# A change to a kernel

A Trainium2 kernel in Tile for eight cores. Each change is traced through the code before it is run; then its result is given, and at the end why.

## The inputs

From the reference program:

~~~python
D_MODEL = 1024
BATCH = 1
SEQ = 1024
DEPTH = 1
EPS = 1e-6
POOL_WINDOWS = (2, 4, 8, 16)
N_POOL_GROUPS = len(POOL_WINDOWS)
POOL_WIDTH = D_MODEL // 2
POOL_GC = POOL_WIDTH // N_POOL_GROUPS
HEAD_DIM = 64
N_Q_HEADS = (D_MODEL // 2) // HEAD_DIM
N_KV_HEADS = 2
GROUP = N_Q_HEADS // N_KV_HEADS
ATTN_WIDTH = N_Q_HEADS * HEAD_DIM
KV_WIDTH = N_KV_HEADS * HEAD_DIM
WINDOW = 128
BLOCK = 128
NEG_INF = -1e30
ROPE_THETA = 500000.0
ROT_DIM = HEAD_DIM // 4
N_BRANCHES = 2
GATE_WIDTH = N_BRANCHES * D_MODEL
IN_SPLITS = (POOL_WIDTH, POOL_WIDTH + ATTN_WIDTH, POOL_WIDTH + ATTN_WIDTH + KV_WIDTH,
             POOL_WIDTH + ATTN_WIDTH + 2 * KV_WIDTH)
IN_WIDTH = POOL_WIDTH + ATTN_WIDTH + 2 * KV_WIDTH + GATE_WIDTH
D_FF = 4 * D_MODEL
kernel_name = "hybrid_pool_swa_sink_gated_block"
_drawn_inputs = setup_float32
def setup_float32(seed: int = 0) -> dict:
    key = jax.random.key(0)
    ks = jax.random.split(key, 16)
    nrm = jax.random.normal
    f32 = jnp.float32
    def gain(k):
        return 1.0 + 0.1 * nrm(k, (DEPTH, D_MODEL), f32)
    return {
        "x": nrm(ks[0], (BATCH, SEQ, D_MODEL), f32),
        "g_mix_pre": gain(ks[1]),
        "w_in": nrm(ks[2], (DEPTH, D_MODEL, IN_WIDTH), f32) * D_MODEL ** -0.5,
        "b_in": 0.02 * nrm(ks[3], (DEPTH, IN_WIDTH), f32),
        "w_pool": nrm(ks[4], (DEPTH, N_POOL_GROUPS, POOL_GC, POOL_GC), f32) * POOL_GC ** -0.5,
        "pool_scale": 1.0 + 0.1 * nrm(ks[5], (DEPTH, POOL_WIDTH), f32),
        "attn_sinks": 0.5 * nrm(ks[6], (DEPTH, N_Q_HEADS), f32),
        "w_branch_pool": nrm(ks[7], (DEPTH, POOL_WIDTH, D_MODEL), f32) * POOL_WIDTH ** -0.5,
        "w_branch_attn": nrm(ks[8], (DEPTH, ATTN_WIDTH, D_MODEL), f32) * ATTN_WIDTH ** -0.5,
        "w_out": nrm(ks[9], (DEPTH, D_MODEL, D_MODEL), f32) * D_MODEL ** -0.5,
        "g_mix_post": gain(ks[10]),
        "g_mlp_pre": gain(ks[11]),
        "w_up": nrm(ks[12], (DEPTH, D_MODEL, D_FF), f32) * D_MODEL ** -0.5,
        "w_down": nrm(ks[13], (DEPTH, D_FF, D_MODEL), f32) * D_FF ** -0.5,
        "g_mlp_post": gain(ks[14]),
    }
def setup_float32(seed=0):
    import zlib
    import numpy as np
    out = dict(_drawn_inputs(seed))
    spreads = {}
    factors = {'b_in': 3.3, 'attn_sinks': 8.0}
    for name, (base, spread) in spreads.items():
        noise = np.random.default_rng([zlib.crc32(name.encode()), seed]).standard_normal(out[name].shape)
        drawn = base * np.exp(spread * noise) if base else spread * noise
        out[name] = __import__('jax').numpy.asarray(drawn.astype(out[name].dtype))
    for name, factor in factors.items():
        out[name] = (out[name] * factor).astype(out[name].dtype)
    return out
def setup_inputs():
    return {k: jnp.asarray(v).astype(jnp.bfloat16) for k, v in setup_float32(0).items()}
~~~

## The kernel

This version passes the check below. Parts that the changes do not touch are left out, as marked.

~~~python
import numpy as np
import ml_dtypes
from concourse import mybir
import concourse.bass as bass
from concourse.libnrt import logical_to_physical_core_id, get_dma_mask_from_physical, PhysicalAddress
BF = mybir.dt.bfloat16
F32 = mybir.dt.float32
ALU = mybir.AluOpType
ACTF = mybir.ActivationFunctionType
D = 1024
EPS = 1e-6
NEG = -1e30
def input_shard_spec():
    return {
        "x": (None, ("core_a", "core_b", "hbm"), None),
        "w_pool": (None, "hbm", None, None),
        "pool_scale": (None, "hbm"),
        "attn_sinks": (None, "hbm"),
        "w_branch_pool": (None, None, "hbm"),
        "w_branch_attn": (None, None, "hbm"),
        "w_out": (None, "hbm", None),
        "w_up": (None, None, "hbm"),
        "w_down": (None, "hbm", None),
    }
def _tables():
    pos = np.arange(1024, dtype=np.float32)
    inv = np.float32(500000.0) ** (-np.arange(0, 16, 2, dtype=np.float32) / np.float32(16))
    ang = pos[:, None] * inv[None, :].astype(np.float32)
    c, s = np.cos(ang), np.sin(ang)
    rows = np.concatenate([c, c, -s, s], axis=1).astype(np.float32).reshape(8, 128, 32)
    rope = np.zeros((8, 128, 64), dtype=np.float32)
    q = np.arange(128)[:, None]
    k = np.arange(128)[None, :]
    tab = np.zeros((8, 128, 960), dtype=np.float32)
    src = np.arange(128)
    for core in range(8):
        tab[core, :, 128:256] = np.where(k <= q, 0.0, NEG)
        for who in range(2):
            blk = core ^ who
            rope[core, :, who * 32:who * 32 + 32] = rows[blk]
            tab[core, :, who * 256:who * 256 + 128] = np.where((k > q) & (blk > 0), 0.0, NEG)
            for g in range(2):
                w = (2, 4, 8, 16)[2 * (core % 2) + g]
                t = blk * 128 + np.arange(128)
                cnt = np.minimum(t + 1, w).astype(np.float32)
                so = blk * 128 + src
                own = ((so[:, None] <= t[None, :]) & (so[:, None] > t[None, :] - w)) / cnt[None, :]
                own = own - np.eye(128)
                sp = so - 128
                prev = ((sp[:, None] > t[None, :] - w) & (sp[:, None] >= 0)) / cnt[None, :]
                o = 384 + (who * 2 + g) * 128
                tab[core, :, o:o + 128] = own
                o = 896 + (who * 2 + g) * 16
                tab[core, :, o:o + 16] = prev[:, 0:16]
    return rope, tab.astype(ml_dtypes.bfloat16)
def _peer(arm, rank):
    lg = arm.logical - arm.logical % 8 + rank
    ph = logical_to_physical_core_id(lg, arm.node_id_4 & 1, trn_type="TRN2")
    pa = PhysicalAddress.from_phys(ph)
    return pa, get_dma_mask_from_physical(arm.pa.phys, ph)
def _first8(mask):
    bits = [e for e in range(16) if mask >> e & 1][-8:]
    return sum(1 << e for e in bits)
def kernel(tc, ins, outs):
    nc = tc.nc
    out = outs[0]
    G = [list(range(8))]
    POOL, SP, PE = mybir.EngineType.Pool, mybir.EngineType.SP, mybir.EngineType.PE
    ACT, DVE = mybir.EngineType.Activation, mybir.EngineType.DVE
    rope_np, tab_np = _tables()
    rope_d = nc.inline_tensor(rope_np, name="rope_tab")
    tab_d = nc.inline_tensor(tab_np, name="core_tab")
    id_d = nc.inline_tensor(np.eye(128).astype(ml_dtypes.bfloat16), name="ident_tab")
    with (
        tc.tile_pool(name="w", bufs=1) as wp,
        tc.tile_pool(name="a", bufs=1) as ap,
        tc.tile_pool(name="ps", bufs=8, space=bass.MemoryType.PSUM) as psp,
    ):
        def bank(dt=F32):
            n = 512 if dt == F32 else 1024
            return psp.tile([128, n], dt, name="bank", tag="bank")
        def T(name, shape, dt=BF):
            return ap.tile(shape, dt, name=name)
        def W(name, shape, dt=BF, tag=None):
            return wp.tile(shape, dt, name=name, tag=tag or name)
        issued = []
        def after(d, name, reason):
            tc.add_manual_dep(d.ins, name, mybir.DependencyInfo(mybir.DependencyClass.Sync, mybir.DependencyReason.DATA), reason=reason)
        def load(dst, src, depth=3, behind=None):
            d = nc.sync.dma_start(out=dst, in_=src)
            if len(issued) >= depth:
                after(d, issued[-depth].ins.name, "pace")
            if behind is not None:
                after(d, behind.ins.name, "behind")
            issued.append(d)
        xs = T("xs", [128, D])
        ident = T("ident", [128, 128])
# ... lines 98 to 110 left out
        pid = nc.sync.partition_id()
# ... lines 112 to 132 left out
        gpid = nc.gpsimd.partition_id()
# ... lines 134 to 137 left out
        yp = T("yp", [128, 2, 2, 128])
        ypr = T("ypr", [128, 2, 2, 128])
        ya = T("ya", [128, 2, 2, 128])
        yar = T("yar", [128, 2, 2, 128])
# ... lines 142 to 147 left out
        with (
            tc.collective(
                replica_groups=G,
                shared_outs=[prevh[:], hT[:, 1], ypr[:], yar[:], mrecv[:], x2T[:, 1], frecv[0][:], frecv[1][:], frecv[2][:]] + [t[:] for g in gat for t in g],
                sems=15,
            ) as cc,
            tc.manual_schedule(engines={PE, ACT, DVE, POOL, SP}),
        ):
            def send(arm, rank, dst, src, sem, mask_of=lambda m: m):
                pa, m = _peer(arm, rank)
                cc.remote_dma(dst, src, remote_sem=cc.sems[sem], pid=pa.pnc, routing_id=pa.rid, dma_engine_mask=mask_of(m))
            def pair_exchange(dst, src, sem):
                for arm in tc.SwitchCoreId([POOL], n=256):
                    send(arm, (arm.logical % 8) ^ 1, dst, src, sem)
                cc.wait_inc(cc.sems[sem], 16, acquire=[dst])
            def keep_warm(n, wb=None):
                wb = wb or bank()
                for _ in range(n):
                    nc.tensor.matmul(wb[:], lhsT=warm0[:, 0:128], rhs=warm0[:], start=True, stop=True)
            keep_warm(5)
            xh = T("xh", [128, D])
            junk = xh
            ss0 = T("ss0", [128, 2], F32)
            r0 = T("r0", [128, 1], F32)
            nc.scalar.activation(junk[:, 0:512], xs[:, 0:512], ACTF.Square, scale=1.0 / 32, accum_out=ss0[:, 0:1])
            nc.vector.scalar_tensor_tensor(junk[:, 512:1024], xs[:, 512:1024], 1.0 / D, xs[:, 512:1024], op0=ALU.mult, op1=ALU.mult, accum_out=ss0[:, 1:2])
            nc.vector.tensor_scalar(ss0[:, 1:2], ss0[:, 1:2], EPS, None, op0=ALU.add)
            nc.scalar.activation(r0[:], ss0[:, 0:1], ACTF.Sqrt, bias=ss0[:, 1:2])
            gb = bank(BF)
            nc.tensor.transpose(gb[:, 0:8], grow[:], ident[0:8, 0:8])
            gT = T("gT", [128, 8], F32)
            nc.vector.tensor_copy(gT[:], gb[:, 0:8])
            keep_warm(3)
            dr0 = T("dr0", [128, 128])
            nc.vector.reciprocal(r0[:], r0[:])
            nc.vector.tensor_scalar(dr0[:], ident[:], r0[:], None, op0=ALU.mult)
            nc.vector.tensor_copy(
                wkv[:].rearrange("p k (t d) -> p k t d", t=2),
                wkvf[:, :, :, bass.ds(vhb, 1), :].rearrange("p k t h d -> p k t (h d)"))
            for q4 in range(4):
                tb = bank()
                for k in range(2):
                    kk = q4 * 2 + k
                    nc.tensor.matmul(tb[:, k * 128:(k + 1) * 128], lhsT=xs[:, kk * 128:(kk + 1) * 128], rhs=dr0[:], start=True, stop=True)
                if q4 < 2:
                    nc.vector.tensor_tensor(
                        hT[:, 0, 2 * q4:2 * q4 + 2, :], tb[:, 0:256].rearrange("p (k r) -> p k r", k=2),
                        gT[:, 2 * q4:2 * q4 + 2].unsqueeze(2).to_broadcast([128, 2, 128]), op=ALU.mult)
                elif q4 == 2:
                    for k in range(2):
                        kk = q4 * 2 + k
                        nc.scalar.activation(hT[:, 0, kk, :], tb[:, k * 128:(k + 1) * 128], ACTF.Copy, scale=gT[:, kk:kk + 1])
                else:
                    hlast = nc.vector.tensor_tensor(
                        hT[:, 0, 6:8, :], tb[:, 0:256].rearrange("p (k r) -> p k r", k=2),
                        gT[:, 6:8].unsqueeze(2).to_broadcast([128, 2, 128]), op=ALU.mult)
            keep_warm(1)
            nc.scalar.activation(warm[:], one[:], ACTF.Exp)
            pair_exchange(hT[:, 1], hT[:, 0], 0)
            sink = T("sink", [128, 4])
            vecs = T("vecs", [16, 128])
            nc.gpsimd.memset(vecs[:], 0.0)
            brows = bin1[0].rearrange("(k p) -> k p", p=128)
            for t in range(2):
                nc.gpsimd.dma_start(out=vecs[8 + 4 * t:12 + 4 * t, :], in_=brows[bass.ds(ghb * 4 + 10 + 8 * t, 4), :])
            nc.gpsimd.dma_start(out=vecs[0:2, :], in_=ins["pool_scale"][0].rearrange("(k p) -> k p", p=128))
            nc.gpsimd.dma_start(out=sink[:], in_=ins["attn_sinks"][0].partition_broadcast(128))
            wg = W("wg", [128, 8, 2, 512], tag="wg")
            tab = T("tab", [128, 960])
            def load_wg(t, i, behind=None, depth=3):
                load(wg[:, :, t, 256 * i:256 * i + 256], win[:, :, bass.ds(hb * 512 + 1280 + 1024 * t + 256 * i, 256)], behind=behind, depth=depth)
            load_wg(0, 0, hlast, 12)
            load(tab[:], tab_d[:][bass.ds(pid, 1), :, :].rearrange("a p c -> p (a c)"))
            load_wg(0, 1)
            load_wg(1, 0)
            wpool = W("wpool", [128, 2, 128])
            wbp = W("wbp", [128, 4, 512], tag="wbp")
            wba = W("wba", [128, 4, 512], tag="wba")
            wo = W("wo", [128, 4, 1024])
            gpost = T("gpost", [128, D])
# ... lines 228 to 231 left out
            def load_up(i, behind=None):
                load(wup[i][:], ins["w_up"][0].rearrange("(k p) c -> p k c", p=128)[:, :, 256 * i:256 * i + 256], behind=behind)
            def load_dn(i, behind=None):
                load(wdn[i][:], ins["w_down"][0].rearrange("(k p) c -> p k c", p=128)[:, 2 * i:2 * i + 2, :], behind=behind)
            band_o = tab[:, 384:896].rearrange("p (w g r) -> p w g r", w=2, g=2)
            band_p = tab[:, 896:960].rearrange("p (w g r) -> p w g r", w=2, g=2)
            qn = T("qn", [128, 2, 6, 64])
            bb = T("bb", [128, 640])
            def proj(who):
                A, B = bank(), bank()
                for b, w, cn, o in ((A, wkv, 128, 256), (A, wq, 256, 0), (B, wu, 256, 0)):
                    for k in range(8):
                        nc.tensor.matmul(b[:, o:o + cn], lhsT=hT[:, who, k, :], rhs=w[:, k, :], start=(k == 0), stop=(k == 7))
                    if who == 0 and w is wq:
                        for o2, c0, cn2 in ((0, 256, 384), (384, 0, 256)):
                            b2 = bank()
                            nc.tensor.matmul(b2[:, 0:cn2], lhsT=e0[:], rhs=brow[:, c0:c0 + cn2], start=True, stop=True)
                            nc.scalar.copy(bb[:, o2:o2 + cn2], b2[:, 0:cn2])
                qkv = T(f"qkv{who}", [128, 384], F32)
                nc.vector.tensor_tensor(qkv[:], A[:, 0:384], bb[:, 0:384], op=ALU.add)
                src = qkv[:, 0:320].rearrange("p (h d) -> p h d", h=5)
                C16 = rope[:, who, 0:16].unsqueeze(1)
                S16 = rope[:, who, 16:32].unsqueeze(1)
                ta = T(f"ra{who}", [128, 5, 16], F32)
                tb_ = T(f"rb{who}", [128, 5, 16], F32)
                nc.scalar.copy(qn[:, who, 0:5, 16:64], src[:, :, 16:64])
                nc.scalar.copy(big[:, who, 384:448], qkv[:, 320:384])
                nc.vector.tensor_tensor(ta[:], src[:, :, 0:16], C16.to_broadcast([128, 5, 16]), op=ALU.mult)
                nc.vector.tensor_tensor(tb_[:, :, 0:8], src[:, :, 8:16], S16[:, :, 0:8].to_broadcast([128, 5, 8]), op=ALU.mult)
                nc.vector.tensor_tensor(tb_[:, :, 8:16], src[:, :, 0:8], S16[:, :, 8:16].to_broadcast([128, 5, 8]), op=ALU.mult)
                nc.vector.tensor_tensor(qn[:, who, 0:5, 0:16], ta[:], tb_[:], op=ALU.add)
                nc.vector.tensor_copy(qn[:, who, 5, :], qn[:, who, 4, :])
                nc.vector.tensor_tensor(big[:, who, 448:704], B[:, 0:256], bb[:, 384:640], op=ALU.add)
            def qk_transpose(who):
                tb = bank(BF)
                for c in range(3):
                    nc.tensor.transpose(tb[:, c * 128:(c + 1) * 128], qn[:, who, 2 * c:2 * c + 2, :].rearrange("p h d -> p (h d)"), ident[:])
                return nc.vector.tensor_copy(big[:, who, 0:384], tb[:, 0:384])
            vt = T("vt", [128, 16], F32)
            pscT = vt[:, 0:2]
            bgh = T("bgh", [128, 8], F32)
            def gates(who, t, es=range(4), b=None):
                b = b or bank()
                for e in es:
                    for k in range(8):
                        nc.tensor.matmul(b[:, e * 128:(e + 1) * 128], lhsT=wg[:, k, t, e * 128:(e + 1) * 128], rhs=hT[:, who, k, :], start=(k == 0), stop=(k == 7))
                return b
            def tanh(who, t, b):
                for e in range(4):
                    nc.scalar.activation(tho[:, who, t * 4 + e, :], b[:, e * 128:(e + 1) * 128], ACTF.Tanh, bias=bgh[:, t * 4 + e:t * 4 + e + 1], scale=0.5)
            proj(0)
            proj(1)
            svs = {}
            def masks(who):
                for j in range(2):
                    sv = bank()[:].rearrange("p (h k) -> p h k", h=2)
                    nc.tensor.matmul(sv, lhsT=ident[:], rhs=tab[:, who * 128:who * 128 + 256].unsqueeze(1).to_broadcast([128, 2, 256]), start=True, stop=False)
                    svs[who, j] = sv
            qk_transpose(0)
            masks(0)
            klast = qk_transpose(1)
            masks(1)
            vb = bank(BF)
            nc.tensor.transpose(vb[:, 0:16], vecs[:], ident[0:16, 0:16])
            nc.vector.tensor_copy(vt[:], vb[:, 0:16])
            nc.vector.tensor_scalar(bgh[:], vb[:, 8:16], 0.5, None, op0=ALU.mult)
            nsink = T("nsink", [128, 4], F32)
            nc.vector.tensor_scalar(nsink[:], sink[:], -1.0, None, op0=ALU.mult)
            for arm in tc.SwitchCoreId([POOL], n=256):
                r = arm.logical % 8
# ... lines 302 to 305 left out
            load_wg(1, 1, klast)
            load(wpool[:], ins["w_pool"][0].rearrange("g c d -> c g d"))
            for t, nm in ((wbp, "w_branch_pool"), (wba, "w_branch_attn")):
                src = ins[nm][0].rearrange("(k p) c -> p k c", p=128)
                load(t[:, 0:2, :], src[:, bass.ds(hb * 2, 2), :])
                load(t[:, 2:4, :], src[:, bass.ds(2 - hb * 2, 2), :])
            load(gpost[:], ins["g_mix_post"][0].partition_broadcast(128))
            load(gmlp[:], ins["g_mlp_pre"][0].partition_broadcast(128))
            tanh(0, 0, gates(0, 0))
            P = T("P", [128, 2, 4, 256])
            pT = T("pT", [128, 2, 4, 2, 128])
            diag = T("diag", [128, 2, 4, 128])
# ... lines 318 to 320 left out
            esk = T("esk", [128, 8], F32)
            rec = T("rec", [128, 8], F32)
            OWN = (128, 0)
            db = bank()
            dbv = db[:].rearrange("p (w g r) -> p w g r", w=2, g=2)
            dT = T("dT", [128, 2, 2, 128])
            def score(who, j):
                sv = svs[who, j]
                o, p_ = OWN[who], 128 - OWN[who]
                for i in range(2):
                    q = big[j * 64:j * 64 + 64, who, i * 128:i * 128 + 128]
                    nc.tensor.matmul(sv[:, i, o:o + 128], lhsT=q, rhs=big[j * 64:j * 64 + 64, who, 256:384], start=False, stop=False)
                    nc.tensor.matmul(sv[:, i, p_:p_ + 128], lhsT=q, rhs=prevh[j * 64:j * 64 + 64, who, 0:128], start=False, stop=(i == 1))
                hs = slice(who * 4 + j, who * 4 + j + 3, 2)
                nc.vector.tensor_reduce(mx[:, hs], sv, mybir.AxisListType.X, ALU.max)
                nc.vector.scalar_tensor_tensor(negm[:, hs], mx[:, hs], -0.125, nsink[:, j:j + 3:2], op0=ALU.mult, op1=ALU.min)
                for i in range(2):
                    h = 2 * i + j
                    w4 = who * 4 + h
                    nc.scalar.activation(P[:, who, h, :], sv[:, i, :], ACTF.Exp, bias=negm[:, w4:w4 + 1], scale=0.125, accum_out=den[:, w4:w4 + 1])
            def sink_term(who):
                hs = slice(4 * who, 4 * who + 4)
                nc.vector.tensor_tensor(esk[:, hs], negm[:, hs], nsink[:], op=ALU.subtract)
                nc.scalar.activation(esk[:, hs], esk[:, hs], ACTF.Exp)
            def normaliser(who):
                hs = slice(4 * who, 4 * who + 4)
                nc.vector.tensor_tensor(den[:, hs], den[:, hs], esk[:, hs], op=ALU.add)
                nc.vector.reciprocal(rec[:, hs], den[:, hs])
                nc.vector.tensor_tensor(
                    diag[:, who], ident[:].unsqueeze(1).to_broadcast([128, 4, 128]),
                    rec[:, hs].unsqueeze(2).to_broadcast([128, 4, 128]), op=ALU.mult)
            score(0, 0)
            score(0, 1)
# ... lines 354 to 357 left out
            for who in range(2):
                for g in range(2):
                    us = 448 + g * 128
                    nc.tensor.matmul(dbv[:, who, g, :], lhsT=big[:, who, us:us + 128], rhs=band_o[:, who, g, :], start=True, stop=False)
                    nc.tensor.matmul(dbv[:, who, g, 0:16], lhsT=prevh[:, who, us - 256:us - 128], rhs=band_p[:, who, g, :], start=False, stop=True)
            nc.vector.tensor_copy(dT[:], dbv)
            g10 = gates(1, 0)
            g11 = gates(1, 1)
            mb = bank()
            mbv = mb[:].rearrange("p (w g r) -> p w g r", w=2, g=2)
            for g in range(2):
                nc.tensor.matmul(mbv[:, :, g, :], lhsT=wpool[:, g, :], rhs=dT[:, :, g, :], start=True, stop=True)
            for g in range(2):
                ylast = nc.scalar.activation(yp[:, :, g, :], mbv[:, :, g, :], ACTF.Copy, scale=pscT[:, g:g + 1])
            normaliser(0)
            normaliser(1)
            pair_exchange(ypr[:], yp[:], 2)
            load(wo[:], ins["w_out"][0].rearrange("(k p) c -> p k c", p=128), behind=ylast)
            g01 = None
            for who in range(2):
                g01 = gates(0, 1, range(2 * who, 2 * who + 2), g01)
                for h2 in range(2):
                    tb = bank()
                    for i in range(2):
                        for c in range(2):
                            h = h2 * 2 + i
                            nc.tensor.matmul(tb[:, (i * 2 + c) * 128:(i * 2 + c + 1) * 128], lhsT=P[:, who, h, c * 128:(c + 1) * 128], rhs=diag[:, who, h, :], start=True, stop=True)
                    cp = nc.vector.tensor_copy if h2 == 0 else nc.scalar.copy
                    cp(pT[:, who, 2 * h2:2 * h2 + 2].rearrange("p h c r -> p (h c r)"), tb[:])
                if who == 0:
                    tanh(1, 0, g10)
            tanh(1, 1, g11)
            tanh(0, 1, g01)
            nc.scalar.activation(warm[:], one[:], ACTF.Sqrt)
            for who in range(2):
                ob = bank()
                obv = ob[:, 0:256].rearrange("p (c r) -> p c r", c=2)
                oc = OWN[who] // 128
                for h in range(4):
                    lo = (h % 2) * 64
                    o = obv[lo:lo + 64, h // 2, :]
                    nc.tensor.matmul(o, lhsT=prevh[:, who, 128:192], rhs=pT[:, who, h, 1 - oc, :], start=True, stop=False)
                    nc.tensor.matmul(o, lhsT=big[:, who, 384:448], rhs=pT[:, who, h, oc, :], start=False, stop=True)
                ylast = nc.vector.tensor_copy(ya[:, who], obv)
            pair_exchange(yar[:], ya[:], 3)
            for i in range(3):
                load_up(i, ylast if i == 0 else None)
            gg = T("gg", [128, D])
            xg = T("xg", [128, D])
            mg = T("mg", [128, D])
            nc.gpsimd.tensor_tensor(gg[:], gpost[:], gmlp[:], op=ALU.mult)
            nc.gpsimd.tensor_tensor(xg[:], xs[:], gmlp[:], op=ALU.mult)
            mT = T("mT", [128, 2, 4, 128])
            tp = W("tp", [128, 2, 512], F32, tag="wkvf")
            ta = W("ta", [128, 2, 512], F32, tag="wu")
            def branch(y, yr, wgt, who):
                b = bank()
                for e in range(4):
                    for k in range(4):
                        rhs = y[:, who, k, :] if k < 2 else yr[:, 1 - who, k - 2, :]
                        nc.tensor.matmul(b[:, e * 128:(e + 1) * 128], lhsT=wgt[:, k, e * 128:(e + 1) * 128], rhs=rhs, start=(k == 0), stop=(k == 3))
                return b
            def gated(dst, b, t, who, e0_, e1):
                sl = slice(e0_ * 128, e1 * 128)
                nc.vector.scalar_tensor_tensor(dst[:, who, sl], tho[:, who, t * 4 + e0_:t * 4 + e1, :].rearrange("p e r -> p (e r)"), 1.0, b[:, sl], op0=ALU.add, op1=ALU.mult)
                return sl
            for who in (1, 0):
                gated(tp, branch(yp, ypr, wbp, who), 0, who, 0, 4)
            for who in (1, 0):
                b = branch(ya, yar, wba, who)
                for e in (0, 2):
                    gated(ta, b, 1, who, e, e + 2)
                for e in (0, 2):
                    sl = slice(e * 128, e * 128 + 256)
                    nc.vector.tensor_tensor(mT[:, who, e:e + 2].rearrange("p e r -> p (e r)"), tp[:, who, sl], ta[:, who, sl], op=ALU.add)
            for hf in range(2):
                sl = slice(hf * 512, hf * 512 + 512)
                b = bank()
                for k in range(4):
                    nc.tensor.matmul(b[:], lhsT=mT[:, 1, k, :], rhs=wo[:, k, sl], start=(k == 0), stop=(k == 3))
                nc.scalar.copy(mpart[:, hf * 512:hf * 512 + 256], b[:, 0:256])
                mlast = nc.vector.tensor_copy(mpart[:, hf * 512 + 256:hf * 512 + 512], b[:, 256:512])
            for arm in tc.SwitchCoreId([POOL], n=256):
                for hf in range(2):
                    sl = slice(hf * 512, hf * 512 + 512)
                    send(arm, (arm.logical % 8) ^ 1, mrecv[:, sl], mpart[:, sl], 4 + hf)
            for hf in range(2):
                cc.wait_inc(cc.sems[4 + hf], 16, acquire=[mrecv[:, hf * 512:hf * 512 + 512]])
            COLS = ((0, 512), (512, 320), (832, 192))
            ssm = T("ssm", [128, 4], F32)
            mixs, sqs = [], []
            for ci, (c0, cn) in enumerate(COLS):
                b = bank()
                for k in range(4):
                    nc.tensor.matmul(b[:, 0:cn], lhsT=mT[:, 0, k, :], rhs=wo[:, k, c0:c0 + cn], start=(k == 0), stop=False)
                nc.tensor.matmul(b[:, 0:cn], lhsT=ident[:], rhs=mrecv[:, c0:c0 + cn], start=False, stop=True)
                mixs.append(b)
                sqs.append(nc.scalar.activation(junk[:, c0:c0 + cn], b[:, 0:cn], ACTF.Square, scale=1.0 / 32, accum_out=ssm[:, ci:ci + 1]))
            load_up(3, mlast)
            load_up(4)
            def scaled(ci):
                c0, cn = COLS[ci]
                nc.vector.tensor_tensor(mg[:, c0:c0 + cn], mixs[ci][:, 0:cn], gg[:, c0:c0 + cn], op=ALU.mult)
            r1 = T("r1", [128, 1], F32)
            dr1 = T("dr1", [128, 128])
            scaled(0)
            nc.vector.scalar_tensor_tensor(ssm[:, 3:4], ssm[:, 0:1], 4 * EPS, ssm[:, 1:2], op0=ALU.add, op1=ALU.add)
            nc.scalar.activation(r1[:], ssm[:, 2:3], ACTF.Sqrt, bias=ssm[:, 3:4])
            scaled(1)
            nc.vector.reciprocal(r1[:], r1[:])
            nc.vector.tensor_scalar(dr1[:], ident[:], r1[:], None, op0=ALU.mult)
            scaled(2)
            x2t = T("x2t", [128, D], F32)
            x2 = x2t[:]
            fpart = [T(f"fpart{i}", [128, 512 if i == 0 else 256]) for i in range(3)]
            fin = [T(f"fin{i}", [128, 256]) for i in range(4)]
            x2p = [T(f"x2p{i}", [128, 256], F32) for i in range(4)]
            xt = [bank() for _ in range(4)]
            keep_warm(5, xt[3])
            for k in range(8):
                nc.tensor.matmul(xt[k // 2][:, (k % 2) * 128:(k % 2) * 128 + 128], lhsT=xg[:, k * 128:(k + 1) * 128], rhs=ident[:], start=(k % 2 == 0), stop=False)
            for k in range(8):
                nc.tensor.matmul(xt[k // 2][:, (k % 2) * 128:(k % 2) * 128 + 128], lhsT=mg[:, k * 128:(k + 1) * 128], rhs=dr1[:], start=False, stop=(k % 2 == 1))
                if k % 2 == 1:
                    cp = nc.vector.tensor_copy if k % 4 == 1 else nc.scalar.copy
                    xlast = cp(x2T[:, 0, k - 1:k + 1, :].rearrange("p k r -> p (k r)"), xt[k // 2][:, 0:256])
            pair_exchange(x2T[:, 1], x2T[:, 0], 6)
            load_up(5, xlast)
# ... lines 486 to 512 left out
            def up(who, g):
                b = bank()
                for e in range(4):
                    w = wup[g * 2 + e // 2]
                    for k in range(8):
                        nc.tensor.matmul(b[:, e * 128:(e + 1) * 128], lhsT=w[:, k, (e % 2) * 128:(e % 2) * 128 + 128], rhs=x2T[:, who, k, :], start=(k == 0), stop=(k == 7))
                rl = rls[:, who * 4 + g, :]
                nc.scalar.activation(rl, b[:], ACTF.Relu)
                nc.vector.tensor_tensor(ffT[:, who, 4 * g:4 * g + 4, :].rearrange("p e r -> p (e r)"), rl, rl, op=ALU.mult)
            for n, (who, g) in enumerate(((0, 0), (0, 1), (0, 2), (1, 0), (0, 3), (1, 1), (1, 2), (1, 3))):
                up(who, g)
                for i, h in ((i, h) for i in range(4) for h in range(4) if n == 2 + (4 * i + h) // 3):
                    nc.scalar.copy(x2p[i][Q4[h], :], x2t[Q4[i], C4[h]])
            def down(who, bts, c0, cn, last=True, hook=None):
                bs = [bank() for _ in bts]
                for f in range(16):
                    for b, bt in zip(bs, bts):
                        for i in range(4):
                            nc.tensor.matmul(b[Q4[i], 0:cn], lhsT=ffT[:, who, f, Q4[bt]], rhs=wdn[f // 2][:, f % 2, 256 * i + c0:256 * i + c0 + cn], start=(f == 0), stop=(last and f == 15))
                    if hook and hook[0] == f:
                        hook[1](*hook[2:])
                return bs
# ... lines 535 to 538 left out
            frv = [frecv[0][:, 0:256], frecv[0][:, 256:512], frecv[1][:], frecv[2][:]]
            def square(bt, ci, src, cs):
                nc.scalar.activation(junk[:, cs], src, ACTF.Square, scale=1.0 / 32, accum_out=ssf[:, bt, ci:ci + 1])
            def gain(bt, src, cs):
                nc.vector.tensor_tensor(fg[bt][:, cs], src, gfin[:, cs], op=ALU.mult)
            def own(bt, ci, c0, cn, hook=None):
                (b,), cs = down(0, (bt,), c0, cn, hook=hook), slice(c0, c0 + cn)
                nc.vector.tensor_tensor(fg[bt][:, cs], b[:, 0:cn], frv[bt][:, cs], op=ALU.add)
                square(bt, ci, fg[bt][:, cs], cs)
                return fg[bt][:, cs], cs
            def own_pe(bt, ci, c0, cn, hook=None):
                (b,), cs = down(0, (bt,), c0, cn, last=False, hook=hook), slice(c0, c0 + cn)
                for i in range(4):
                    nc.tensor.matmul(b[Q4[i], 0:cn], lhsT=ident[:, Q4[i]], rhs=frv[bt][:, cs], start=False, stop=True)
                square(bt, ci, b[:, 0:cn], cs)
                return b[:, 0:cn], cs
            def high_low(bt, ci, acc):
                ss, hi, lo = ssf[:, bt, ci:ci + 1], hl[:, bt, 0:1], hl[:, bt, 1:2]
                nc.vector.tensor_tensor(hi, ss, acc, op=ALU.add)
                nc.vector.scalar_tensor_tensor(lo, ss, hi, acc, op0=ALU.subtract, op1=ALU.add)
            def root(bt):
                b = bank()
                for i in range(2):
                    for q in Q4:
                        nc.tensor.matmul(b[q, 0:1], lhsT=foldb[:], rhs=hl[:, bt, i:i + 1], start=(i == 0), stop=(i == 1))
                nc.scalar.activation(rf[:, bt:bt + 1], b[:, 0:1], ACTF.Sqrt)
            def final(bt):
                nc.vector.reciprocal(rf[:, bt:bt + 1], rf[:, bt:bt + 1])
                nc.vector.scalar_tensor_tensor(fin[bt][:], fg[bt], rf[:, bt:bt + 1], x2p[bt][:], op0=ALU.mult, op1=ALU.add)
            orow = out[0].rearrange("(r b q) c -> b r q c", b=4, q=32)
            def gather(bt, groups, sem):
                for arm in tc.SwitchCoreId([POOL, SP], n=256):
                    r = arm.logical % 8
                    gi = [r // 4 in g for g in groups].index(True)
                    for q, c in zip(Q4, C4):
                        send(arm, 0, gat[bt][r // 4][Q4[r % 4], c], fin[bt][q, :], sem + gi)
                    if r == 0:
                        for gi, gr in enumerate(groups):
                            inc = 4 * sum(bin(_peer(arm, 4 * j + k)[1]).count("1") for j in gr for k in range(4))
                            cc.wait_inc(cc.sems[sem + gi], inc, acquire=[gat[bt][j][:] for j in gr])
                            for j in gr:
                                nc.sync.dma_start(out=orow[bt, 4 * j:4 * j + 4], in_=gat[bt][j][:])
# ... lines 581 to 610 left out
~~~

## The check

Each version is built for the chip and then run in the instruction-level simulator with its race detector on. The run must end, and the outputs must be finite and agree with the reference within bounds. A version can fail by a data race, a semaphore race, a deadlock, NaN or inf, wrong values, a read of memory that it has not written, or a refusal by the build. The simulator fills memory that was never written with NaN and refuses most reads of bytes that still belong to an earlier tile. Tile gives a tile its slot at its first write; tiles of one tag take their slots in the order in which the code first writes them, while other ready work may be reordered; a deadlock over slots is found when the kernel is built.

## Change 1, to the kernel above

~~~diff
--- before.py
+++ after.py
@@ -29,16 +29,12 @@
     c, s = np.cos(ang), np.sin(ang)
     rows = np.concatenate([c, c, -s, s], axis=1).astype(np.float32).reshape(8, 128, 32)
     rope = np.zeros((8, 128, 64), dtype=np.float32)
-    q = np.arange(128)[:, None]
-    k = np.arange(128)[None, :]
-    tab = np.zeros((8, 128, 960), dtype=np.float32)
+    tab = np.zeros((8, 128, 576), dtype=np.float32)
     src = np.arange(128)
     for core in range(8):
-        tab[core, :, 128:256] = np.where(k <= q, 0.0, NEG)
         for who in range(2):
             blk = core ^ who
             rope[core, :, who * 32:who * 32 + 32] = rows[blk]
-            tab[core, :, who * 256:who * 256 + 128] = np.where((k > q) & (blk > 0), 0.0, NEG)
             for g in range(2):
                 w = (2, 4, 8, 16)[2 * (core % 2) + g]
                 t = blk * 128 + np.arange(128)
@@ -48,9 +44,9 @@
                 own = own - np.eye(128)
                 sp = so - 128
                 prev = ((sp[:, None] > t[None, :] - w) & (sp[:, None] >= 0)) / cnt[None, :]
-                o = 384 + (who * 2 + g) * 128
+                o = (who * 2 + g) * 128
                 tab[core, :, o:o + 128] = own
-                o = 896 + (who * 2 + g) * 16
+                o = 512 + (who * 2 + g) * 16
                 tab[core, :, o:o + 16] = prev[:, 0:16]
     return rope, tab.astype(ml_dtypes.bfloat16)
 def _peer(arm, rank):
@@ -74,11 +70,15 @@
     with (
         tc.tile_pool(name="w", bufs=1) as wp,
         tc.tile_pool(name="a", bufs=1) as ap,
-        tc.tile_pool(name="ps", bufs=8, space=bass.MemoryType.PSUM) as psp,
+        tc.tile_pool(name="ps", bufs=1, space=bass.MemoryType.PSUM) as psp,
     ):
-        def bank(dt=F32):
+        turn = []
+        def bank(dt=F32, at=None):
             n = 512 if dt == F32 else 1024
-            return psp.tile([128, n], dt, name="bank", tag="bank")
+            if at is None:
+                at = (4, 0, 2, 7, 3, 1, 5, 6)[len(turn) % 8]
+                turn.append(at)
+            return psp.tile([128, n], dt, name="bank", tag=f"bank{at}")
         def T(name, shape, dt=BF):
             return ap.tile(shape, dt, name=name)
         def W(name, shape, dt=BF, tag=None):
@@ -161,9 +161,23 @@
                     send(arm, (arm.logical % 8) ^ 1, dst, src, sem)
                 cc.wait_inc(cc.sems[sem], 16, acquire=[dst])
             def keep_warm(n, wb=None):
-                wb = wb or bank()
+                wb = wb or bank(at=0)
                 for _ in range(n):
                     nc.tensor.matmul(wb[:], lhsT=warm0[:, 0:128], rhs=warm0[:], start=True, stop=True)
+            mk = T("mk", [128, 384])
+            flag = T("flag", [128, 8], F32)
+            nc.gpsimd.memset(mk[:], 0.0)
+            nc.gpsimd.affine_select(out=mk[:, 128:256], in_=mk[:, 128:256], compare_op=ALU.is_ge, fill=NEG, base=0, pattern=[[-1, 128]], channel_multiplier=1)
+            nc.gpsimd.affine_select(out=mk[:, 256:384], in_=mk[:, 256:384], compare_op=ALU.is_gt, fill=NEG, base=0, pattern=[[1, 128]], channel_multiplier=-1)
+            nc.gpsimd.memset(flag[:], 0.0)
+            nc.gpsimd.memset(flag[:, bass.ds(gpid, 1)], NEG)
+            for who in range(2):
+                nc.gpsimd.tensor_scalar(mk[:, who * 256:who * 256 + 128], mk[:, 256:384], flag[:, who:who + 1], None, op0=ALU.add)
+            svs = {}
+            def mask(who, j):
+                sv = bank(at=4 + 2 * who + j)[:].rearrange("p (h k) -> p h k", h=2)
+                nc.tensor.matmul(sv, lhsT=ident[:], rhs=mk[:, who * 128:who * 128 + 256].unsqueeze(1).to_broadcast([128, 2, 256]), start=True, stop=False)
+                svs[who, j] = sv
             keep_warm(5)
             xh = T("xh", [128, D])
             junk = xh
@@ -173,11 +187,13 @@
             nc.vector.scalar_tensor_tensor(junk[:, 512:1024], xs[:, 512:1024], 1.0 / D, xs[:, 512:1024], op0=ALU.mult, op1=ALU.mult, accum_out=ss0[:, 1:2])
             nc.vector.tensor_scalar(ss0[:, 1:2], ss0[:, 1:2], EPS, None, op0=ALU.add)
             nc.scalar.activation(r0[:], ss0[:, 0:1], ACTF.Sqrt, bias=ss0[:, 1:2])
-            gb = bank(BF)
+            gb = bank(BF, 1)
             nc.tensor.transpose(gb[:, 0:8], grow[:], ident[0:8, 0:8])
             gT = T("gT", [128, 8], F32)
             nc.vector.tensor_copy(gT[:], gb[:, 0:8])
-            keep_warm(3)
+            mask(0, 0)
+            mask(0, 1)
+            mask(1, 0)
             dr0 = T("dr0", [128, 128])
             nc.vector.reciprocal(r0[:], r0[:])
             nc.vector.tensor_scalar(dr0[:], ident[:], r0[:], None, op0=ALU.mult)
@@ -185,7 +201,7 @@
                 wkv[:].rearrange("p k (t d) -> p k t d", t=2),
                 wkvf[:, :, :, bass.ds(vhb, 1), :].rearrange("p k t h d -> p k t (h d)"))
             for q4 in range(4):
-                tb = bank()
+                tb = bank(at=q4)
                 for k in range(2):
                     kk = q4 * 2 + k
                     nc.tensor.matmul(tb[:, k * 128:(k + 1) * 128], lhsT=xs[:, kk * 128:(kk + 1) * 128], rhs=dr0[:], start=True, stop=True)
@@ -201,7 +217,7 @@
                     hlast = nc.vector.tensor_tensor(
                         hT[:, 0, 6:8, :], tb[:, 0:256].rearrange("p (k r) -> p k r", k=2),
                         gT[:, 6:8].unsqueeze(2).to_broadcast([128, 2, 128]), op=ALU.mult)
-            keep_warm(1)
+            mask(1, 1)
             nc.scalar.activation(warm[:], one[:], ACTF.Exp)
             pair_exchange(hT[:, 1], hT[:, 0], 0)
             sink = T("sink", [128, 4])
@@ -213,13 +229,13 @@
             nc.gpsimd.dma_start(out=vecs[0:2, :], in_=ins["pool_scale"][0].rearrange("(k p) -> k p", p=128))
             nc.gpsimd.dma_start(out=sink[:], in_=ins["attn_sinks"][0].partition_broadcast(128))
             wg = W("wg", [128, 8, 2, 512], tag="wg")
-            tab = T("tab", [128, 960])
+            tab = T("tab", [128, 576])
             def load_wg(t, i, behind=None, depth=3):
                 load(wg[:, :, t, 256 * i:256 * i + 256], win[:, :, bass.ds(hb * 512 + 1280 + 1024 * t + 256 * i, 256)], behind=behind, depth=depth)
             load_wg(0, 0, hlast, 12)
-            load(tab[:], tab_d[:][bass.ds(pid, 1), :, :].rearrange("a p c -> p (a c)"))
             load_wg(0, 1)
             load_wg(1, 0)
+            load(tab[:], tab_d[:][bass.ds(pid, 1), :, :].rearrange("a p c -> p (a c)"))
             wpool = W("wpool", [128, 2, 128])
             wbp = W("wbp", [128, 4, 512], tag="wbp")
             wba = W("wba", [128, 4, 512], tag="wba")
@@ -233,18 +249,18 @@
                 load(wup[i][:], ins["w_up"][0].rearrange("(k p) c -> p k c", p=128)[:, :, 256 * i:256 * i + 256], behind=behind)
             def load_dn(i, behind=None):
                 load(wdn[i][:], ins["w_down"][0].rearrange("(k p) c -> p k c", p=128)[:, 2 * i:2 * i + 2, :], behind=behind)
-            band_o = tab[:, 384:896].rearrange("p (w g r) -> p w g r", w=2, g=2)
-            band_p = tab[:, 896:960].rearrange("p (w g r) -> p w g r", w=2, g=2)
+            band_o = tab[:, 0:512].rearrange("p (w g r) -> p w g r", w=2, g=2)
+            band_p = tab[:, 512:576].rearrange("p (w g r) -> p w g r", w=2, g=2)
             qn = T("qn", [128, 2, 6, 64])
             bb = T("bb", [128, 640])
             def proj(who):
-                A, B = bank(), bank()
+                A, B = bank(at=2 * who), bank(at=2 * who + 1)
                 for b, w, cn, o in ((A, wkv, 128, 256), (A, wq, 256, 0), (B, wu, 256, 0)):
                     for k in range(8):
                         nc.tensor.matmul(b[:, o:o + cn], lhsT=hT[:, who, k, :], rhs=w[:, k, :], start=(k == 0), stop=(k == 7))
                     if who == 0 and w is wq:
-                        for o2, c0, cn2 in ((0, 256, 384), (384, 0, 256)):
-                            b2 = bank()
+                        for o2, c0, cn2, at in ((0, 256, 384, 2), (384, 0, 256, 3)):
+                            b2 = bank(at=at)
                             nc.tensor.matmul(b2[:, 0:cn2], lhsT=e0[:], rhs=brow[:, c0:c0 + cn2], start=True, stop=True)
                             nc.scalar.copy(bb[:, o2:o2 + cn2], b2[:, 0:cn2])
                 qkv = T(f"qkv{who}", [128, 384], F32)
@@ -263,15 +279,14 @@
                 nc.vector.tensor_copy(qn[:, who, 5, :], qn[:, who, 4, :])
                 nc.vector.tensor_tensor(big[:, who, 448:704], B[:, 0:256], bb[:, 384:640], op=ALU.add)
             def qk_transpose(who):
-                tb = bank(BF)
+                tb = bank(BF, 2 * who)
                 for c in range(3):
                     nc.tensor.transpose(tb[:, c * 128:(c + 1) * 128], qn[:, who, 2 * c:2 * c + 2, :].rearrange("p h d -> p (h d)"), ident[:])
                 return nc.vector.tensor_copy(big[:, who, 0:384], tb[:, 0:384])
             vt = T("vt", [128, 16], F32)
             pscT = vt[:, 0:2]
             bgh = T("bgh", [128, 8], F32)
-            def gates(who, t, es=range(4), b=None):
-                b = b or bank()
+            def gates(who, t, b, es=range(4)):
                 for e in es:
                     for k in range(8):
                         nc.tensor.matmul(b[:, e * 128:(e + 1) * 128], lhsT=wg[:, k, t, e * 128:(e + 1) * 128], rhs=hT[:, who, k, :], start=(k == 0), stop=(k == 7))
@@ -281,20 +296,15 @@
                     nc.scalar.activation(tho[:, who, t * 4 + e, :], b[:, e * 128:(e + 1) * 128], ACTF.Tanh, bias=bgh[:, t * 4 + e:t * 4 + e + 1], scale=0.5)
             proj(0)
             proj(1)
-            svs = {}
-            def masks(who):
-                for j in range(2):
-                    sv = bank()[:].rearrange("p (h k) -> p h k", h=2)
-                    nc.tensor.matmul(sv, lhsT=ident[:], rhs=tab[:, who * 128:who * 128 + 256].unsqueeze(1).to_broadcast([128, 2, 256]), start=True, stop=False)
-                    svs[who, j] = sv
             qk_transpose(0)
-            masks(0)
+            g00 = gates(0, 0, bank(at=1), range(2))
             klast = qk_transpose(1)
-            masks(1)
-            vb = bank(BF)
+            gates(0, 0, g00, range(2, 4))
+            vb = bank(BF, 3)
             nc.tensor.transpose(vb[:, 0:16], vecs[:], ident[0:16, 0:16])
             nc.vector.tensor_copy(vt[:], vb[:, 0:16])
             nc.vector.tensor_scalar(bgh[:], vb[:, 8:16], 0.5, None, op0=ALU.mult)
+            tanh(0, 0, g00)
             nsink = T("nsink", [128, 4], F32)
             nc.vector.tensor_scalar(nsink[:], sink[:], -1.0, None, op0=ALU.mult)
             for arm in tc.SwitchCoreId([POOL], n=256):
@@ -311,7 +321,7 @@
                 load(t[:, 2:4, :], src[:, bass.ds(2 - hb * 2, 2), :])
             load(gpost[:], ins["g_mix_post"][0].partition_broadcast(128))
             load(gmlp[:], ins["g_mlp_pre"][0].partition_broadcast(128))
-            tanh(0, 0, gates(0, 0))
+            g10 = gates(1, 0, bank(at=0), range(2))
             P = T("P", [128, 2, 4, 256])
             pT = T("pT", [128, 2, 4, 2, 128])
             diag = T("diag", [128, 2, 4, 128])
@@ -321,7 +331,7 @@
             esk = T("esk", [128, 8], F32)
             rec = T("rec", [128, 8], F32)
             OWN = (128, 0)
-            db = bank()
+            db = bank(at=2)
             dbv = db[:].rearrange("p (w g r) -> p w g r", w=2, g=2)
             dT = T("dT", [128, 2, 2, 128])
             def score(who, j):
@@ -360,24 +370,24 @@
                     us = 448 + g * 128
                     nc.tensor.matmul(dbv[:, who, g, :], lhsT=big[:, who, us:us + 128], rhs=band_o[:, who, g, :], start=True, stop=False)
                     nc.tensor.matmul(dbv[:, who, g, 0:16], lhsT=prevh[:, who, us - 256:us - 128], rhs=band_p[:, who, g, :], start=False, stop=True)
+            normaliser(0)
             nc.vector.tensor_copy(dT[:], dbv)
-            g10 = gates(1, 0)
-            g11 = gates(1, 1)
-            mb = bank()
+            normaliser(1)
+            gates(1, 0, g10, range(2, 4))
+            g11 = gates(1, 1, bank(at=3))
+            mb = bank(at=1)
             mbv = mb[:].rearrange("p (w g r) -> p w g r", w=2, g=2)
             for g in range(2):
                 nc.tensor.matmul(mbv[:, :, g, :], lhsT=wpool[:, g, :], rhs=dT[:, :, g, :], start=True, stop=True)
             for g in range(2):
                 ylast = nc.scalar.activation(yp[:, :, g, :], mbv[:, :, g, :], ACTF.Copy, scale=pscT[:, g:g + 1])
-            normaliser(0)
-            normaliser(1)
             pair_exchange(ypr[:], yp[:], 2)
             load(wo[:], ins["w_out"][0].rearrange("(k p) c -> p k c", p=128), behind=ylast)
-            g01 = None
+            g01 = bank(at=4)
             for who in range(2):
-                g01 = gates(0, 1, range(2 * who, 2 * who + 2), g01)
+                gates(0, 1, g01, range(2 * who, 2 * who + 2))
                 for h2 in range(2):
-                    tb = bank()
+                    tb = bank(at=(5, 6, 7, 2)[2 * who + h2])
                     for i in range(2):
                         for c in range(2):
                             h = h2 * 2 + i
@@ -390,7 +400,7 @@
             tanh(0, 1, g01)
             nc.scalar.activation(warm[:], one[:], ACTF.Sqrt)
             for who in range(2):
-                ob = bank()
+                ob = bank(at=(1, 5)[who])
                 obv = ob[:, 0:256].rearrange("p (c r) -> p c r", c=2)
                 oc = OWN[who] // 128
                 for h in range(4):
@@ -410,8 +420,8 @@
             mT = T("mT", [128, 2, 4, 128])
             tp = W("tp", [128, 2, 512], F32, tag="wkvf")
             ta = W("ta", [128, 2, 512], F32, tag="wu")
-            def branch(y, yr, wgt, who):
-                b = bank()
+            def branch(y, yr, wgt, who, at):
+                b = bank(at=at)
                 for e in range(4):
                     for k in range(4):
                         rhs = y[:, who, k, :] if k < 2 else yr[:, 1 - who, k - 2, :]
@@ -422,9 +432,9 @@
                 nc.vector.scalar_tensor_tensor(dst[:, who, sl], tho[:, who, t * 4 + e0_:t * 4 + e1, :].rearrange("p e r -> p (e r)"), 1.0, b[:, sl], op0=ALU.add, op1=ALU.mult)
                 return sl
             for who in (1, 0):
-                gated(tp, branch(yp, ypr, wbp, who), 0, who, 0, 4)
+                gated(tp, branch(yp, ypr, wbp, who, 7 - who), 0, who, 0, 4)
             for who in (1, 0):
-                b = branch(ya, yar, wba, who)
+                b = branch(ya, yar, wba, who, 2 - 2 * who)
                 for e in (0, 2):
                     gated(ta, b, 1, who, e, e + 2)
                 for e in (0, 2):
@@ -432,7 +442,7 @@
                     nc.vector.tensor_tensor(mT[:, who, e:e + 2].rearrange("p e r -> p (e r)"), tp[:, who, sl], ta[:, who, sl], op=ALU.add)
             for hf in range(2):
                 sl = slice(hf * 512, hf * 512 + 512)
-                b = bank()
+                b = bank(at=3 + hf)
                 for k in range(4):
                     nc.tensor.matmul(b[:], lhsT=mT[:, 1, k, :], rhs=wo[:, k, sl], start=(k == 0), stop=(k == 3))
                 nc.scalar.copy(mpart[:, hf * 512:hf * 512 + 256], b[:, 0:256])
@@ -447,7 +457,7 @@
             ssm = T("ssm", [128, 4], F32)
             mixs, sqs = [], []
             for ci, (c0, cn) in enumerate(COLS):
-                b = bank()
+                b = bank(at=(1, 5, 6)[ci])
                 for k in range(4):
                     nc.tensor.matmul(b[:, 0:cn], lhsT=mT[:, 0, k, :], rhs=wo[:, k, c0:c0 + cn], start=(k == 0), stop=False)
                 nc.tensor.matmul(b[:, 0:cn], lhsT=ident[:], rhs=mrecv[:, c0:c0 + cn], start=False, stop=True)
@@ -472,7 +482,7 @@
             fpart = [T(f"fpart{i}", [128, 512 if i == 0 else 256]) for i in range(3)]
             fin = [T(f"fin{i}", [128, 256]) for i in range(4)]
             x2p = [T(f"x2p{i}", [128, 256], F32) for i in range(4)]
-            xt = [bank() for _ in range(4)]
+            xt = [bank(at=i) for i in (0, 2, 7, 3)]
             keep_warm(5, xt[3])
             for k in range(8):
                 nc.tensor.matmul(xt[k // 2][:, (k % 2) * 128:(k % 2) * 128 + 128], lhsT=xg[:, k * 128:(k + 1) * 128], rhs=ident[:], start=(k % 2 == 0), stop=False)
~~~

### Trace

1. Hunks in order.
 - `_tables`: `tab` shrinks from 960 to 576 columns; the masks go, and the bands move to 0 and 512.
 - PSUM pool: `bufs=1`, tags `bank0` to `bank7`; an unplaced `bank()` follows the rotation 4,0,2,7,3,1,5,6.
 - `keep_warm`: bank 0. New `mk` [128,384] bf16, `flag` [128,8] fp32, six or more Pool instructions, and `mask()` in banks 4 to 7.
 - `gb` to bank 1; three `keep_warm` matmuls become three masks; `tb` to bank `q4`; the last `keep_warm(1)` becomes `mask(1, 1)`.
 - The `tab` load moves behind `load_wg(1, 0)`; `band_o` and `band_p` are resliced.
 - `proj`, `qk_transpose`, `gates`, `vb`: fixed banks. `masks` is gone; gates(0,0), `tanh(0, 0, g00)` and half of g10 move earlier.
 - `db`, `mb`, `g01`, `tb`, `ob`, `branch`, wo banks, `mixs`, `xt`: fixed banks. The normalisers move around the `dT` copy.

2. Table offsets. `o = (who * 2 + g) * 128` gives 0,128,256,384, ending at 512. `o = 512 + (who * 2 + g) * 16` gives 512 to 560, ending at 576. The slices `tab[:, 0:512]` and `tab[:, 512:576]` use the same (w,g,r) order. The destination tile is also [128,576], so the DMA shapes match.

3. Does `mk` hold the old masks? `memset(mk, 0)` writes all 384 columns, so no NaN remains. Columns 128:256 keep 0 where p-k >= 0, else NEG: the old `k <= q`. Columns 256:384 keep 0 where k-p > 0: the old `k > q`. The old table also needed `blk > 0`, with `blk = core ^ who`, which is zero only when core equals who. `flag[:, bass.ds(gpid, 1)]` puts NEG in column core, and `flag[:, who:who + 1]` reads column who: NEG for core 0/who 0 and core 1/who 1, else 0. The index reaches 7 and `flag` has 8 columns.

4. In-place hazard: who=0 writes `mk[:, 0:128]` from `mk[:, 256:384]`; who=1 then rewrites 256:384 in place. Does who=0 read the altered block? No, it comes first on Pool and Tile tracks the write after the read. Every operand stays on its own partition, so each Q7 core reads only partitions it wrote. The Trainium skill's warning on consecutive Pool instructions concerns partitions written by a different core; none here, and Tile's semaphores apply besides.

5. Value check: on a blocked block the sums are -1e30 or -2e30, finite in bf16. The identity matmul adds zeros times finite values, so no NaN arises. The own-block diagonal stays unmasked, so `mx` is a real score, and exp of the masked entries is 0. `mask(0,j)` reads columns 0:256 (previous, causal), `mask(1,j)` reads 128:384 (causal, previous); `OWN = (128, 0)` agrees.

6. Legality: Pool touches only SBUF here; `flag` is a [P,1] fp32 pointer scalar. The moving operand of `mask` has 2*256 = 512 columns, one bank. `gpid` is defined on Pool before the block, and nothing in the mask build waits for PE. PE waiting for `mk` in `mask(0, 0)` therefore cannot form a cycle.

7. Do the open mask groups survive until `score`? The Trainium skill's PSUM page says a `first_mm` matmul clears bits for its whole bank in the quadrants it writes. Between the masks and score, the printed writes go to: `tb` banks 0,1,2,3; proj(0) 0,1 with `b2` 2,3; proj(1) 2,3; `qk_transpose` 0 and 2; g00 1; `vb` 3; g10 0. Banks 4 to 7 receive none, so the score matmuls with `start=False` add to the mask.

8. With one slot per tag, is each old tile's last access ahead of the new tile's first write in code order? First part:
 - bank 0: warm-up (no reader), `tb` q4=0 (hT multiply), A0 (`qkv0`), transpose 0 (copy to `big`), g10.
 - bank 1: `gb` (`gT` copy), `tb` q4=1, B0 (last DVE line of proj(0)), g00, `mb`. The readers of g00 are `tanh(0, 0, g00)`, before `mb`.
 - bank 2: `tb` q4=2 (ACT), `b2` (copy to `bb`), A1 (`qkv1`), transpose 1 (`klast`), `db`. `db` is requested early but written only at the band matmuls.
 - bank 3: `tb` q4=3, `b2`, B1, `vb` (`vt` and `bgh`), g11.
 Each reader stands before the next writer.

9. Second part.
 - bank 4: svs[0,0] is read by score(0,0) before g01; g01 is read by `tanh(0, 1, g01)` before the wo matmul hf=1.
 - bank 5: svs[0,1], then `tb` (who 0, h2 0), copied by DVE, then `ob` who=1, copied to `ya`, then mixs[1].
 - bank 6: svs[1,0], `tb` (who 0, h2 1), branch yp who=1 (7-1=6), mixs[2].
 - bank 7: svs[1,1], `tb` (who 1, h2 0), branch yp who=0, xt[2].
 - bank 2: `db` (`dT` copy), `tb` (who 1, h2 1), branch ya who=0, xt[1].
 - bank 0: g10 (`tanh(1, 0, g10)`), branch ya who=1, xt[0].
 - bank 1: `mb` (`yp`), `ob` who=0, mixs[0].
 - bank 3: g11 (`tanh(1, 1, g11)`), wo hf=0, xt[3].
 The score(1,·) calls are in left-out lines 354 to 357, ahead of all of these. No backward wait appears.

10. Split groups: g00, g10 and g01 are each filled in two parts with another bank's work between. Each e runs k=0..7 complete before the next e's start clears the bits, so completed sums are data that nobody adds to. No reader comes between the halves: the tanh calls follow the second half in every case.

11. Loads. gates(0,0) e=0,1 needs `wg` columns 0:256 of t=0, from `load_wg(0, 0, hlast, 12)`; e=2,3 needs `load_wg(0, 1)`. `load_wg(1, 1, klast)` waits for the copy after transpose 1, which on PE follows the first half of g00. Does this close a loop? The needed `wg` loads and `tab` are issued on SP before `load_wg(1, 1)`, so no. `tab` is now first read by `band_o`, long after its load, with Tile ordering it.

12. Moved tanh: needs `bgh`, written on the line before, and g00 complete on PE. `tho` must already exist; its creation is left out. The lines newly passed over are `nsink`, the core switch, the left-out lines 302 to 305, and loads, an unlikely home for that tile. ACT reaches score afterwards, and no producer of g00 waits for score.

13. Moved normalisers: `normaliser(0)` needs `den` and `esk`. No printed line calls `sink_term`, so its calls lie in lines 354 to 357, still before both. `dT` now waits for DVE work that depends on the ACT exps; those depend on score, whose matmuls precede the band matmuls on PE. No cycle.

14. Rotation from `up` on: the next turns are 4,0,2,7,3,1,5,6. `up` reads its bank in the same call, and `root` does too. `down` holds `len(bts)` banks until its caller reads them. A deadlock between two tiles placed by the rotation would need the first kept over eight turns. No printed function does that; its callers in lines 486 to 512 and 581 to 610 are left out.

15. Signatures: all printed `gates` calls pass `b`, both `branch` calls pass `at`, and `masks` has no printed caller left. SBUF: `mk` 768 B plus `flag` 32 B against 768 B saved in `tab`, a growth of 32 B.

16. Weighing: no fault is found. The riskiest access is the long-lived mask accumulation in banks 4 to 7, closed by the `at=` values of steps 7 and 9, with the one-slot tags closed by each reader preceding the next writer. The remaining risk is in the left-out users of the rotation. The forecast is a pass.

Verdict before the run: it passes the check (chance of passing: 87 in 100).

### Result

The version passed the check.

## Why change 1 passed

A near version read memory that it had not written, or went out of bounds:

~~~text
concourse.bass_interp.WorkerFailure: Worker process crashed during simulation: 3 (exit code 1), 4 (exit code 1), 7 (exit code 1), 8 (exit code 1)
Worker 3 raised RuntimeError: Attempt to read data for sbuf tensor bgh_525 (id: 79) accessed memory that's uninitialized
(The other workers' errors are in this exception's `raised`, and on stderr.)
~~~

From that version to this one:

~~~diff
--- before.py
+++ after.py
@@ -301,9 +301,9 @@
             klast = qk_transpose(1)
             gates(0, 0, g00, range(2, 4))
-            tanh(0, 0, g00)
             vb = bank(BF, 3)
             nc.tensor.transpose(vb[:, 0:16], vecs[:], ident[0:16, 0:16])
             nc.vector.tensor_copy(vt[:], vb[:, 0:16])
             nc.vector.tensor_scalar(bgh[:], vb[:, 8:16], 0.5, None, op0=ALU.mult)
+            tanh(0, 0, g00)
             nsink = T("nsink", [128, 4], F32)
             nc.vector.tensor_scalar(nsink[:], sink[:], -1.0, None, op0=ALU.mult)
~~~

The change could most easily have broken at the moved `tanh(0, 0, g00)`. Each activation in `tanh` takes `bias=bgh[:, t * 4 + e:t * 4 + e + 1]`, so `bgh` must have a writer earlier in the code. Its only printed writer is `nc.vector.tensor_scalar(bgh[:], vb[:, 8:16], 0.5, None, op0=ALU.mult)`, and in this version the call stands directly after it. Tile then makes ACT wait for the VectorE write.

The near version had the same call before `vb = bank(BF, 3)`. At that point no instruction had written `bgh`, so there was no write for the read to wait on, and the run stopped with "sbuf tensor bgh_525 (id: 79) accessed memory that's uninitialized". The two versions differ only in the place of that line.

The rule comes from the code and the message: dependencies follow the order in which the code writes the accesses, and a read placed ahead of the first write gets none. The other half of the call is sound as well: `gates(0, 0, g00, range(2, 4))` completes the bank before `tanh` reads it, and `mb = bank(at=1)`, the next tile of that tag, is written later.

On a chip. No chip run of this version is shown, and a pass in the simulator leaves that open.

The trace in hindsight. The forecast was right. Step 12 decided it: "needs `bgh`, written on the line before". Its word on `tho` rested on left-out lines; the pass settles that doubt. Step 14 guessed at the callers of the rotation in left-out lines, and the pass settles that for the build and the run. Step 13 inferred the `sink_term` calls from left-out lines, also borne out.

One false step. Step 14 places callers of `down` in lines 486 to 512, but those lines stand before `def down`, and two of its callers, `own` and `own_pe`, are printed; the left-out lines after the definition are 535 to 538 and 581 to 610. Its start of the rotation at `up` also assumes that no left-out line before `up` calls `bank()` without a place.

Step 1 is true but loose in "six or more Pool instructions"; the code adds seven: two memsets of `mk` and `flag`, one memset of the flag column, two `affine_select`, two `tensor_scalar`.

Step 16 named the mask banks as riskiest; the near version failed at `bgh` instead.

To carry over. When a change moves a consumer earlier in a Tile kernel, check every operand of each instruction it issues, the per-partition bias included, for a writer that stands earlier in the code.
